# A change to a kernel

A Trainium2 kernel in Tile for eight cores. Each change is traced through the code before it is run; then its result is given, and at the end why.

## The inputs

From the reference program:

~~~python
D_MODEL = 1024
BATCH = 1
SEQ = 1024
DEPTH = 2
N_META = 16
ATT_HEAD_DIM = 64
ATT_HEADS = D_MODEL // ATT_HEAD_DIM
ATT_KV_HEADS = ATT_HEADS // 8
ATT_WIDTH = ATT_HEADS * ATT_HEAD_DIM
ATT_KV_WIDTH = ATT_KV_HEADS * ATT_HEAD_DIM
WINDOW = 128
ATT_BLOCK = 128
ROT_DIM = ATT_HEAD_DIM // 4
ROPE_THETA = 500000.0
M_HEADS = 4
M_V_DIM = D_MODEL // M_HEADS
M_QK_DIM = M_V_DIM // 2
M_WIDTH = M_HEADS * M_V_DIM
M_QK_WIDTH = M_HEADS * M_QK_DIM
CHUNK = 64
CONV_K = 4
MIX_WIDTH = ATT_WIDTH + M_WIDTH
SPLIT_SIZES = (ATT_WIDTH, ATT_KV_WIDTH, ATT_KV_WIDTH, ATT_WIDTH,
               M_QK_WIDTH, M_QK_WIDTH, M_WIDTH, M_HEADS, M_HEADS, M_WIDTH, M_WIDTH)
IN_WIDTH = sum(SPLIT_SIZES)
EPS = 1e-6
NEG = -1e30
kernel_name = "hymba_swa_sink_mlstm_hybrid"
_drawn_inputs = setup_float32
def setup_float32(seed: int = 0) -> dict:
    key = jax.random.key(0)
    ks = jax.random.split(key, 13)
    f32 = jnp.float32
    n = lambda k, shape, s: jax.random.normal(k, shape, f32) * s
    return {
        "x": n(ks[0], (BATCH, SEQ, D_MODEL), 1.0),
        "meta": n(ks[1], (N_META, D_MODEL), 1.0),
        "norm_g": 1.0 + n(ks[2], (DEPTH, D_MODEL), 0.02),
        "w_in": n(ks[3], (DEPTH, D_MODEL, IN_WIDTH), D_MODEL ** -0.5),
        "attn_q_norm_g": 1.0 + n(ks[4], (DEPTH, ATT_HEAD_DIM), 0.02),
        "attn_k_norm_g": 1.0 + n(ks[5], (DEPTH, ATT_HEAD_DIM), 0.02),
        "attn_sink": n(ks[6], (DEPTH, ATT_HEADS), 0.5),
        "mlstm_conv_w": n(ks[7], (DEPTH, CONV_K, 2 * M_QK_WIDTH), CONV_K ** -0.5),
        "mlstm_conv_b": n(ks[8], (DEPTH, 2 * M_QK_WIDTH), 0.02),
        "mlstm_b_i": n(ks[9], (DEPTH, M_HEADS), 0.1),
        "mlstm_b_f": jnp.linspace(3.0, 6.0, M_HEADS, dtype=f32)[None, :] + n(ks[10], (DEPTH, M_HEADS), 0.1),
        "mlstm_out_norm_g": 1.0 + n(ks[11], (DEPTH, M_WIDTH), 0.02),
        "w_out": n(ks[12], (DEPTH, MIX_WIDTH, D_MODEL), 0.5 * MIX_WIDTH ** -0.5),
    }
def setup_float32(seed=0):
    import zlib
    import numpy as np
    out = dict(_drawn_inputs(seed))
    spreads = {}
    factors = {'norm_g': 8.0,
     'attn_q_norm_g': 8.0,
     'attn_k_norm_g': 8.0,
     'attn_sink': 8.0,
     'mlstm_conv_b': 48.505,
     'mlstm_b_i': 64.0,
     'mlstm_out_norm_g': 8.0}
    for name, (base, spread) in spreads.items():
        noise = np.random.default_rng([zlib.crc32(name.encode()), seed]).standard_normal(out[name].shape)
        drawn = base * np.exp(spread * noise) if base else spread * noise
        out[name] = __import__('jax').numpy.asarray(drawn.astype(out[name].dtype))
    for name, factor in factors.items():
        out[name] = (out[name] * factor).astype(out[name].dtype)
    return out
def setup_inputs():
    return {k: jnp.asarray(v).astype(jnp.bfloat16) for k, v in setup_float32(0).items()}
~~~

## The kernel

This version passes the check below. Parts that the changes do not touch are left out, as marked.

~~~python
import math
import numpy as np
from concourse import mybir
import concourse.bass as bass
F = mybir.dt.float32
H = mybir.dt.float16
B = mybir.dt.bfloat16
U = mybir.dt.uint16
A = mybir.ActivationFunctionType
O = mybir.AluOpType
X = mybir.AxisListType.X
ET = mybir.EngineType
# ... lines 13 to 16 left out
NT = 9
WD = 273
FA, FB = 292, 258
GA, GB = 580, 514
GROUPS = ((0, 1, 2, 3, 4), (5, 6, 7, 8))
def input_shard_spec():
    return {}
def _consts():
# ... lines 25 to 27 left out
    mk = np.zeros((128, 2, WD), np.float32)
    mk[:, 0, 0:128], mk[:, 0, 128:256] = prev, own
    mk[:, 1, 16:144], mk[:, 1, 144:272] = prev, own
    mk0 = np.full((128, 2, WD), -1e30, np.float32)
    mk0[:, 0, 257:273] = own[:, 0:16]
    mk0[:, 1, 0:16] = own[:, 0:16]
    maskT = np.where(t[:, None] <= t[None, :], 1e30, -1e30).astype(np.float32)
# ... lines 35 to 38 left out
    rope = np.concatenate([c, c, -s, s], 1).astype(np.float32)
    rt = np.zeros((128, NT, 32), np.float32)
    rt[:16, 0] = rope[:16]
    for j in range(8):
        rt[:, j + 1] = rope[16 + 128 * j:16 + 128 * (j + 1)]
    oneh = np.zeros((8, 8), np.float32)
# ... lines 45 to 47 left out
    return mk, mk0, maskT, rt, oneh
def kernel(tc, ins, outs):
# ... lines 50 to 52 left out
    V, S, G, PE = nc.vector, nc.scalar, nc.gpsimd, nc.tensor
    D = nc.sync
    pid = nc.sync.partition_id()
    hp = pid // 2
    hf = pid % 2
    kvh = pid // 4
    mk_np, mk0_np, maskT_np, rt_np, oneh_np = _consts()
    def const(a, name, dt=None):
        return nc.inline_tensor(a.astype(dt) if dt else a, name=name)
    bf = ml_dtypes.bfloat16
    with tc.sbuf_pool(name="cst", bufs=1) as cp, tc.sbuf_pool(name="wk", bufs=2) as wp, \
            tc.psum_pool(name="ps", bufs=1) as pp:
        def ct(shape, dt, name):
            return cp.tile(shape, dt, name=name)
        def pa(shape, dt, name):
# ... lines 68 to 85 stand in the diff
        rcv = [ct([128, 8, FA], U, "rcvA"), ct([128, 8, FB], U, "rcvB")]
        wqk = rcv[0][:].rearrange("p a b -> p (a b)")[:, 0:1536].bitcast(B).rearrange("p (k c) -> p k c", k=8)
# ... lines 88 to 102 stand in the diff
                D.dma_start(Wo[l][:, 4 * q:4 * q + 4, :], wv[:, 4 * q:4 * q + 4, bass.ds(hf * 512, 512)])
        cw = ins["mlstm_conv_w"][:, :, :].rearrange("l t (s c) -> (l t) s c", s=2)
        cb = ins["mlstm_conv_b"][:, :].rearrange("l (s c) -> l s c", s=2)
        for s in range(2):
            D.dma_start(rows[16 + 8 * s:24 + 8 * s, :], cw[:, s, bass.ds(hp * 128, 128)])
        D.dma_start(rows[32:36, :], cb[:, :, bass.ds(hp * 128, 128)].rearrange("l s c -> (l s) c"))
# ... lines 109 to 138 stand in the diff
        V.tensor_copy(I16[:], Ibf[:])
        V.tensor_copy(I32[:], Ibf[:])
        ones = ct([128, 272], H, "ones")
        V.memset(ones[:], 1.0)
        onef = ct([128, 128], F, "onef")
        V.memset(onef[:], 1.0)
        neg = ct([128, 128], B, "neg")
# ... lines 146 to 150 left out
        shI = ct([16, 128], H, "shI")
        shJ = ct([16, 128], H, "shJ")
# ... lines 153 to 156 left out
        xT = ct([128, 8, 8, 128], B, "xT")
        xmT = ct([128, 8, 16], B, "xmT")
        Wlo = ct([128, 8, 192], H, "Wlo")
        W0h = W[0][:].bitcast(H)
        nxA = xn[:, 0:8 * GA].rearrange("p (r f) -> p r f", r=8)
        nxB = xn[:, 8 * GA:8 * (GA + GB)].rearrange("p (r f) -> p r f", r=8)
        nxv = (nxA.bitcast(H), nxB.bitcast(H))
        nxf = (nxA.bitcast(F), nxB.bitcast(F))
        kT = ct([128, 2, 1152], H, "kT")
        va = ct([128, NT, 64], H, "va")
        vm = ct([128, 128], H, "vm")
        xc = ct([128, 2, 1043], H, "xc")
        qk = ct([128, 2, 1040], H, "qk")
        vaug = ct([128, NT, 130], H, "vaug")
        qnb = [[ct([128, 7, 64], H, f"qn{l}{i}") for i in range(2)] for l in range(2)]
        C32 = ct([128, 129], F, "C32")
        C16 = ct([128, 129], H, "C16")
# ... lines 174 to 181 stand in the diff
        for i in range(2):
            G.memset(qnb[1][i][:], 0.0)
        def tn(j):
            return 16 if j == 0 else 128
# ... lines 186 to 249 stand in the diff
                for g in range(2):
                    for k in range(4):
                        PE.transpose(t[:, 4 * g + k, :], xo[:, g, 128 * k:128 * k + 128], Ibf[:])
                for k in range(4):
                    PE.transpose(m[:, k, :], xmo[:, 128 * k:128 * k + 128], Ibf[0:16, 0:16])
                S.copy(hT[:, :, 16:144], t[:, 0:4, :])
                S.copy(hT[:, :, 144:272], t[:, 4:8, :])
                S.copy(hT[:, :, 0:16], m[:])
            class Layer:
                pass
            def make(l):
                L = Layer()
                last = l == 1
                cc = 16.0 if last else 1.0
                Wx = W[1][:] if last else W0h
                gtk = wp.tile([128, 4, NT], F, name="gtk")
                rsT = wp.tile([128, 5, NT], F, name="rsT")
                rows_ = [None, None]
                carry = [None]
                st = {}
                def nl(j, k):
                    if not last:
                        return xmT[:, k, :] if j == 0 else xT[:, j - 1, k, :]
# ... lines 273 to 287 left out
                def scale(g):
                    js = GROUPS[g]
                    a, n = js[0], len(js)
                    if last:
                        v = nxf[g]
                        xi = 289 if g == 0 else 256
                        V.tensor_tensor(ssx[:, max(a, 1):a + n], v[:, 0::2, xi], v[:, 1::2, xi], O.add)
                        if g == 0:
                            V.tensor_tensor(ssx[:, 0:1], v[:, 0, 288:289], v[:, 1, 288:289], O.add)
                    ms = wp.tile([128, 8], F, name="ms")
                    r0 = wp.tile([128, 8], F, name="r0")
                    V.tensor_scalar(ms[:, 0:n], ssx[:, a:a + n], 1.0 / 1024, 1e-6, O.mult, O.add)
                    G.tensor_tensor(r0[:, 0:n], ms[:, 0:n], nhalf[:, 0:n], O.pow)
                    r16 = wp.tile([128, 8], H, name="r16")
                    V.tensor_scalar(r16[:, 0:n], r0[:, 0:n], cc, None, O.mult)
                    V.tensor_scalar(rsT[:, 0, a:a + n], r0[:, 0:n], cc, None, O.mult)
                    V.tensor_scalar(rsT[:, 1, a:a + n], r0[:, 0:n], cc / 2, None, O.mult)
                    V.tensor_scalar(rsT[:, 2, a:a + n], ms[:, 0:n], 1e-6 / cc ** 2, None, O.mult)
                    V.scalar_tensor_tensor(rsT[:, 3, a:a + n], ms[:, 0:n], 128.0 / cc, r0[:, 0:n], O.mult, O.mult)
                    V.tensor_scalar(rsT[:, 4, a:a + n], r0[:, 0:n], cc / 256, None, O.mult)
                    for js2 in ((0, 1, 2), (3, 4)) if g == 0 else (js,):
                        w = sum(tn(j) for j in js2)
                        b0 = c0(js2[0])
                        t = pb([128, 512], F, "rsb")
                        for j in js2:
                            o = c0(j) - b0
                            PE.matmul(t[:, o:o + tn(j)], r16[:, j - a:j - a + 1].to_broadcast([128, 128]), I16[:, 0:tn(j)], start=True, stop=True)
                        V.tensor_copy(rsB[:, b0:b0 + w], t[:, 0:w])
                def gates(g):
                    js = GROUPS[g]
                    a, n = js[0], len(js)
                    gp = pb([128, 5, 2], F, "gp")
                    for j in js:
                        for k in range(8):
                            PE.matmul(gp[0:tn(j), j - a, :], nl(j, k), Wif[l][:, k, :], start=k == 0, stop=k == 7)
                    if g == 0:
                        V.memset(gsb[:, 0, 0:1], -1e30)
                        V.memset(gsb[:, 1, 0:1], 60.0)
                        V.tensor_scalar(gsb[0:16, :, 0], gp[0:16, 0, :], rsT[0:16, 0, 0:1], None, O.mult)
                        V.tensor_tensor(gsb[:, :, 1:5], gp[:, 1:5, :].rearrange("p j s -> p s j"),
                                        rsT[:, 0, 1:5].unsqueeze(1).to_broadcast([128, 2, 4]), O.mult)
                    else:
# ... lines 330 to 335 stand in the diff
                        return wp.tile([128, n], dt, name=name, tag={"Mr": "nax", "aw": "xf"}.get(name, name), bufs=bufs)
                    xf = gt("xf")
                    V.tensor_scalar(xf[:], gr[:, 1, :], biff[:, l, 1:2], None, O.add)
                    nax = gt("nax")
                    V.scalar_tensor_tensor(nax[:], xf[:], -1.0, xf[:], O.mult, O.min)
                    S.activation(nax[:], nax[:], A.Exp)
                    S.activation(nax[:], nax[:], A.Ln, bias=1.0)
                    V.scalar_tensor_tensor(xf[:], xf[:], 0.0, nax[:], O.min, O.subtract)
                    Fc = gt("Fc")
                    V.tensor_tensor_scan(Fc[:], xf[:], zf[:], 0.0, O.add, O.add)
                    Gs = gt("Gs")
# ... lines 347 to 352 stand in the diff
                    gxs = wp.tile([1, 32], F, name="gxs", bufs=1)
                    V.tensor_copy(gxs[:], gx[0:1, 0:32])
                    rr = wp.tile([1, 128], F, name="rr")
                    V.memset(rr[:], 0.0)
                    init = 0.0
                    if g == 1:
                        V.tensor_copy(rr[0:1, 0:1], carry[0][0:1, 5:6])
# ... lines 360 to 365 stand in the diff
                    Mr = gt("Mr")
                    V.tensor_tensor_scan(Mr[:], Gs[:], Gs[:], rc[:, 0:1], O.max, O.max)
                    nM = gt("nM", bufs=2)
                    V.tensor_scalar(nM[:], Mr[:], -1.0, None, O.mult)
                    tk = wp.tile([128, 3, 128], F, name="tk", bufs=1)
                    G.tensor_scalar(tk[:, 0, :], Gs[:], LNLAM, None, O.add)
                    bw = gt("bw", 1)
                    V.tensor_scalar(bw[:], Mr[:, 127:128], -1.0, LNLAM, O.mult, O.add)
                    S.activation(tk[:, 1, :], Gs[:], A.Exp, bias=bw[:, 0:1])
                    V.tensor_tensor(Fc[:], nM[:], Fc[:], O.subtract)
                    V.tensor_scalar(Fc[:], Fc[:], THR, 80.0, O.add, O.min)
                    S.activation(tk[:, 2, :], Fc[:], A.Exp)
                    aw = gt("aw")
                    S.activation(aw[:], Mr[:], A.Exp, bias=rc[:, 0:1], scale=-1.0)
                    a16 = gt("a16", 128, H, 2)
# ... lines 381 to 386 stand in the diff
                    PE.matmul(gk[:, 3, :], onef[:], dd[:], start=True, stop=True)
                    V.tensor_copy(gtk[:, :, a:a + n], gk[:, :, 0:n])
                    rows_[g] = (nM, a16)
                def conv_in(p, s):
                    w = 272 if p == 0 else 256
                    b0 = c0(0 if p == 0 else 2 * p + 1)
                    z = pa([128, 272], F, "zcv")
# ... lines 394 to 401 left out
                def conv_out(p, s):
                    w = 272 if p == 0 else 256
                    b0 = c0(0 if p == 0 else 2 * p + 1)
                    z = pa([128, 272], F, "zcv2")
# ... lines 406 to 409 left out
                    S.activation(th[:, 0:w], z[:, 0:w], A.Tanh, scale=0.5)
                    V.scalar_tensor_tensor(qk[:, s, b0:b0 + w], th[:, 0:w], 1.0, z[:, 0:w], O.add, O.mult)
                def zq(j):
                    T = tn(j)
                    z = pa([128, 256], F, "zq")
                    for k in range(8):
                        PE.matmul(z[0:T, :], nl(j, k), Wx[:, k, 0:256], start=k == 0, stop=k == 7 and last, skip_group_check=True)
                        if not last:
                            PE.matmul(z[0:T, 0:192], nl(j, k), Wlo[:, k, :], start=False, stop=k == 7, skip_group_check=True)
                    z3 = z[0:T, 0:192].rearrange("p (h d) -> p h d", d=64)
                    sq = wp.tile([128, 3, 64], F, name="sqq", bufs=1)
                    S.activation(sq[0:T], z3, A.Square)
                    qg = wp.tile([128, 3, 64], F, name="qg")
                    V.tensor_tensor(qg[0:T], z3, gq2[0:T, l], O.mult)
                    S.activation(va[0:T, j, :], z[0:T, 192:256], A.Copy, scale=rsT[0:T, 0, j:j + 1])
# ... lines 425 to 427 left out
                    G.tensor_scalar(rs[0:T, 0:3], ss[0:T, 0:3], 1.0 / 64, rsT[0:T, 2, j:j + 1], O.mult, O.add)
                    rs2 = wp.tile([128, 4], F, name="rsq2")
                    G.tensor_tensor(rs2[0:T, 0:3], rs[0:T, 0:3], nhalf[0:T, 0:3], O.pow)
                    cosb = rope[0:T, j, 0:16].unsqueeze(1).to_broadcast([T, 3, 16])
                    ra = wp.tile([128, 3, 16], F, name="ra")
                    rb = wp.tile([128, 3, 16], F, name="rb2")
                    G.tensor_tensor(ra[0:T], qg[0:T, :, 0:16], cosb, O.mult)
# ... lines 435 to 440 stand in the diff
                        V.tensor_tensor(qn[0:T, 0:5:2, :], qg[0:T], rsb, O.mult)
                    else:
                        n32 = wp.tile([128, 3, 64], F, name="n32")
                        V.tensor_tensor(n32[0:T], qg[0:T], rsb, O.mult)
# ... lines 445 to 451 stand in the diff
                    for k in range(8):
                        PE.matmul(z[0:T, :], nl(j, k), Wx[:, k, 256:768], start=k == 0, stop=k == 7)
                    skip = last and j == 0
                    if not skip:
                        th = wp.tile([128, 384], F, name="thg")
                        S.activation(th[0:T], z[0:T, 0:384], A.Tanh, scale=rsT[0:T, 1, j:j + 1])
                    S.activation(vaug[0:T, j, 0:128], z[0:T, 384:512], A.Copy, scale=rsT[0:T, 0, j:j + 1])
                    if skip:
                        return
                    ga = wp.tile([128, 256], H, name="ga", bufs=3)
                    gmm = wp.tile([128, 128], H, name="gmm", bufs=4)
                    V.scalar_tensor_tensor(ga[0:T], th[0:T, 0:256], 1.0, z[0:T, 0:256], O.add, O.mult)
                    V.scalar_tensor_tensor(gmm[0:T], th[0:T, 256:384], 1.0, ga[0:T, 128:256], O.add, O.mult)
                    st[j].update(ga=ga, gm=gmm)
                def qkT(j):
                    T = tn(j)
                    qn = qnb[l][j % 2]
                    nt = 3 if last else 4
                    t = pb([128, 4, 128], H, "qkt")
                    for i in range(nt):
                        o = 2 * i if i < 3 else 5
                        PE.transpose(t[:, i, 0:T], qn[0:T, o:o + 2, :].rearrange("p h d -> p (h d)"), I16[0:T, 0:T])
                    qT = wp.tile([128, 2, 128], H, name="qT")
                    S.copy(qT[:, :, 0:T], t[:, 0:2, 0:T])
                    V.tensor_copy(kT[:, 0:nt - 2, 128 * j:128 * j + T], t[:, 2:nt, 0:T])
# ... lines 477 to 482 left out
                def scores(j):
# ... lines 484 to 490 left out
                        s = pp.tile([128, WD], F, name="S", tag="S", bufs=2)
# ... lines 492 to 509 left out
                def PT(j):
                    T = tn(j)
                    c = slice(c0(j), c0(j) + T)
                    t = pb([128, 6, 128], H, "pt")
                    if j < 8:
                        PE.transpose(t[0:T, 5, :], qk[:, 1, c], I16[:])
                        kw = wp.tile([128, 128], H, name="kw", bufs=3)
                        S.activation(kw[0:T], t[0:T, 5, :], A.Copy, scale=gtk[0:T, 1, j:j + 1])
                        st[j]["kw"] = kw
                    if last and j == 0:
                        return
                    P = st[j]["P"]
                    PE.transpose(t[:, 4, 0:T], P[0:T, 161:289], I16[0:T, 0:T])
                    pt = wp.tile([128, 5, 128], H, name="ptS")
                    if j > 0:
                        for i, o in enumerate((0, 128, 289, 417)):
                            PE.transpose(t[:, i, :], P[:, o:o + 128], I16[:])
                        V.tensor_copy(pt[:], t[:, 0:5, :])
                    else:
                        V.tensor_copy(pt[:, 4, 0:T], t[:, 4, 0:T])
                    st[j]["pt"] = pt
                def pv(j):
# ... lines 532 to 545 left out
                def ml1(j):
                    if last and j == 0:
                        return
                    T = tn(j)
                    c = slice(c0(j), c0(j) + T)
                    g = 0 if j < 5 else 1
                    nM, a16 = rows_[g]
                    i = j - 5 * g
                    m = pb([128, 3, 128], F, "m")
                    PE.matmul(m[0:T, 1, 0:T], I32[:, i:i + 1].to_broadcast([128, T]), nM[:, 0:T], start=True, stop=True)
                    PE.matmul(m[0:T, 0, 0:T], qk[:, 1, c], qk[:, 0, c], start=True, stop=True)
                    if j > 0:
                        PE.matmul(m[:, 2, 0:T], I16[:, i:i + 1].to_broadcast([128, 128]), a16[:, 0:T], start=True, stop=True)
                    ar = wp.tile([128, 128], F, name="ar")
                    V.scalar_tensor_tensor(ar[0:T, 0:T], m[0:T, 1, 0:T], gtk[0:T, 0, j:j + 1], maskT[0:T, 0:T], O.add, O.min)
                    S.activation(ar[0:T, 0:T], ar[0:T, 0:T], A.Exp)
                    es = wp.tile([128, 128], H, name="es")
                    V.tensor_tensor(es[0:T, 0:T], ar[0:T, 0:T], m[0:T, 0, 0:T], O.mult)
                    st[j]["es"] = es
                    if j > 0:
                        qa = wp.tile([128, 128], H, name="qa")
                        V.tensor_tensor(qa[:], qk[:, 0, c], m[:, 2, :], O.mult)
                        st[j]["qa"] = qa
                def ml2(j):
                    T = tn(j)
                    if not (last and j == 0):
# ... lines 572 to 580 left out
                        jk = wp.tile([128, 128], F, name="jk", bufs=1)
# ... lines 582 to 589 left out
                    if j < 8:
# ... lines 591 to 596 left out
                        G.tensor_copy(C16[:], C32[:])
                def yT(j):
                    if last and j == 0:
                        return
                    T = tn(j)
                    y = st[j]["y"]
                    t = pb([128, 2, 128], H, "yt")
                    for i in range(2):
                        PE.transpose(t[:, i, 0:T], y[0:T, i, :], I16[0:T, 0:T])
                    if j < 5:
                        v = snd[0][:].bitcast(H)[:, :, 0:288].rearrange("p s (c t) -> p s c t", c=2)
                    else:
                        v = snd[1][:].bitcast(H)[:, :, 0:256].rearrange("p s (c t) -> p s c t", c=2)
                    if j == 0:
                        for i in range(2):
                            V.tensor_copy(v[:, :, i, 0:16], t[:, i, 0:16].unsqueeze(1).to_broadcast([128, 8, 16]))
                    else:
                        a, o = (j - 1, 16) if j < 5 else (j - 5, 0)
                        for i in range(2):
                            V.tensor_copy(v[:, 2 * a + i, :, o:o + 128], t[:])
                def a2a(g):
                    tile_mesh_alltoall_device(tc, rcv[g][:], snd[g][:], replica_groups=RG, stream=f"a2a{l}{g}")
# ... lines 619 to 625 stand in the diff
                    V.tensor_tensor(ssum[:, :, 0:nt], rf[:, 0::2, q0:q0 + nt], rf[:, 1::2, q0:q0 + nt], O.add)
                    V.tensor_scalar(ssum[:, :, 0:nt], ssum[:, :, 0:nt], 1.0 / 256, 1e-6, O.mult, O.add)
# ... lines 628 to 633 stand in the diff
                    lo = xo_ if last else 0
                    for b in range(2):
                        rb = pa([128, 2, 144], F, "rbm")
                        for i in range(2):
                            hd = 2 * b + i
                            if lo < xo_:
                                PE.matmul(rb[:, i, 0:16], rsm[:, hd, 0:1].to_broadcast([128, 128]), I32[:, 0:16], start=True, stop=True)
                            PE.matmul(rb[:, i, xo_:wid], rsm[:, hd, nt - 1:nt].to_broadcast([128, 128]), I32[:], start=True, stop=True)
                        for i in range(2):
                            for q in range(2):
                                k = 4 * b + 2 * i + q
                                V.scalar_tensor_tensor(mix[:, k, lo:wid], rh[:, k, wid + lo:2 * wid], cols[:, 36 + 8 * l + k:37 + 8 * l + k],
# ... lines 646 to 654 stand in the diff
                        pay = wp.tile([128, GA if g == 0 else GB], U, name="pay", tag="pay", bufs=1)
                        sq = wp.tile([128, 4, 144], F, name="sqh", bufs=1)
                        ph = pay[:, 0:4 * nw].bitcast(H).rearrange("p (k t) -> p k t", k=4)
                        for b in range(2):
                            y = pa([128, 2, 144], F, "yo")
# ... lines 660 to 663 left out
                            hv = hT[:, 2 * b:2 * b + 2, hs]
                            V.scalar_tensor_tensor(hv, y[:, :, 0:nw], 64.0, hv, O.mult, O.add)
                            S.activation(sq[:, 2 * b:2 * b + 2, 0:nw], hv, A.Square)
                            V.tensor_tensor(ph[:, 2 * b:2 * b + 2, :], hv, gh[:, 2 * b:2 * b + 2].unsqueeze(2).to_broadcast([128, 2, nw]), O.mult)
                        ex[g] = (pay, sq)
# ... lines 669 to 674 stand in the diff
                        eo = xT[:].rearrange("p a k t -> p (a k t)")[:, 4096 * g:4096 * g + 4096].rearrange("p (r d) -> p r d", r=8)
                        tile_mesh_allgather_device(tc, eo, po[:], "R P F -> S P R F", replica_groups=RG, stream=f"ago{g}")
                        ov = outs[0][0, 512 * g:512 * g + 512, :].rearrange("(a p) (h d) -> p a h d", p=128, h=2)
                        ev = eo.rearrange("p (a h) d -> p a h d", h=2)
                        for h in range(2):
                            D.dma_start(ov[:, :, h, :], ev[:, :, h, :])
                def op_c(g):
                    pay, sq = ex[g]
                    n = 2 if g == 0 else 1
                    t = pb([128, 2], F, "ssh")
                    for i in range(n):
                        o = 16 * i if g == 0 else 0
                        for k in range(4):
                            PE.matmul(t[:, i:i + 1], sq[:, k, o:o + 128], onef[:, 0:1], start=k == 0, stop=k == 3)
                    q0 = 288 if g == 0 else 256
                    V.tensor_copy(pay[:].bitcast(F)[:, q0:q0 + n], t[:, 0:n])
                    dst = nxA if g == 0 else nxB
                    tile_mesh_allgather_device(tc, dst, pay[:], "R P F -> S P R F", replica_groups=RG, stream=f"agh{g}")
                def h_tok(g):
                    o = 16 if g == 0 else 144
                    t = pa([128, 4, 128], F, "ht")
# ... lines 696 to 721 stand in the diff
                    if i < NT:
# ... lines 723 to 768 stand in the diff
            L1.op_a(1)
            L1.op_b(1)
~~~

## The check

Each version is built for the chip and then run in the instruction-level simulator with its race detector on. The run must end, and the outputs must be finite and agree with the reference within bounds. A version can fail by a data race, a semaphore race, a deadlock, NaN or inf, wrong values, a read of memory that it has not written, or a refusal by the build. The simulator fills memory that was never written with NaN and refuses most reads of bytes that still belong to an earlier tile. Tile gives a tile its slot at its first write; tiles of one tag take their slots in the order in which the code first writes them, while other ready work may be reordered; a deadlock over slots is found when the kernel is built. The race detector takes semaphore waits and drains, with what follows from them, as order. Queue order serves between TensorE's matmuls and transposes, except in the row-tile case below; on another engine it does not order a compute instruction's write after an earlier compute instruction's read, whatever the distance. It also counts as data races, when nothing orders them, two engines on one PSUM bank and 32-partition quadrant, reads included; two matmuls from different row tiles of one tiling mode into one bank and quadrant; and two Pool instructions in which different Q7 cores both read or both write the same 16 partitions, the cores being counted from each operand's start partition. A wait on an engine's compute instruction covers its earlier compute instructions. Most reads of SBUF or PSUM bytes last written under another tensor's name are refused, padding included.

## Change 1, to the kernel above

~~~diff
--- before.py
+++ after.py
@@ -68,18 +68,20 @@
             return pp.tile(shape, dt, name=name, tag="A", bufs=3)
         def pb(shape, dt, name):
             return pp.tile(shape, dt, name=name, tag="B", bufs=3)
+        NR = 56
+        rows = ct([NR, 128], B, "rows")
         Ibf = ct([128, 128], B, "Ibf")
-        S.dma_start(Ibf[:], const(np.eye(128), "c_ibf", bf)[:, :])
         xm = ct([16, 1024], B, "xm")
-        S.dma_start(xm[:], ins["meta"][:, :])
         xn = ct([128, 8 * (GA + GB)], U, "xn")
         xtok = xn[:, 0:8192].bitcast(B).rearrange("p (j d) -> p j d", j=8)
-        NR = 56
-        rows = ct([NR, 128], B, "rows")
+        xd = ins["x"][0].rearrange("(j p) d -> p j d", p=128)
+        S.dma_start(Ibf[:], const(np.eye(128), "c_ibf", bf)[:, :])
+        S.dma_start(xtok[:, 0, :], xd[:, 0, :])
         S.dma_start(rows[0:16, :], ins["norm_g"][:, :].rearrange("l (k p) -> (l k) p", p=128))
-        for j in range(8):
-            S.dma_start(xtok[:, j, :], ins["x"][0, 128 * j:128 * j + 128, :])
         S.dma_start(rows[36:52, :], ins["mlstm_out_norm_g"][:, :].rearrange("l (k p) -> (l k) p", p=128))
+        S.dma_start(xm[:], ins["meta"][:, :])
+        for j, n in ((1, 1), (2, 2), (4, 2), (6, 2)):
+            S.dma_start(xtok[:, j:j + n, :], xd[:, j:j + n, :])
         W = [ct([128, 8, 1024], B, f"W{l}") for l in range(2)]
         Wif8 = [ct([128, 8, 8], B, f"Wif8{l}") for l in range(2)]
         snd = [ct([128, 8, FA], U, "sndA"), ct([128, 8, FB], U, "sndB")]
@@ -88,15 +90,16 @@
         sB = snd[1][:].rearrange("p a b -> p (a b)").bitcast(B)
         xo, xmo = sB[:, 0:1024].rearrange("p (g d) -> p g d", g=2), sB[0:16, 1024:1536]
         Wo = [ct([128, 16, 512], B, f"Wo{l}") for l in range(2)]
-        def load_w(l):
+        def load_w(l, part):
             wv = ins["w_in"][l].rearrange("(k p) c -> p k c", p=128)
-            D.dma_start(Wif8[l][:], wv[:, :, 4352:4360])
             for (o, n, d) in ((pid * 128, 128, 0), (1024 + kvh * 64, 64, 128), (1152 + kvh * 64, 64, 192),
                               (2304 + hp * 128, 128, 768), (2816 + hp * 128, 128, 896),
                               (1280 + pid * 128, 128, 256), (5384 + pid * 128, 128, 384),
-                              (4360 + pid * 128, 128, 512), (3328 + pid * 128, 128, 640)):
+                              (4360 + pid * 128, 128, 512), (3328 + pid * 128, 128, 640))[part]:
                 dst = wqk if l == 0 and d < 192 else W[l][:]
                 D.dma_start(dst[:, :, d:d + n], wv[:, :, bass.ds(o, n)])
+        def load_if(l):
+            D.dma_start(Wif8[l][:], ins["w_in"][l].rearrange("(k p) c -> p k c", p=128)[:, :, 4352:4360])
         def load_wo(l):
             wv = ins["w_out"][l].rearrange("(k p) c -> p k c", p=128)
             for q in range(4):
@@ -109,30 +112,31 @@
         D.dma_start(rows[52:56, :], ins["norm_g"][1, bass.ds(hf * 512, 512)].rearrange("(k p) -> k p", p=128))
         oneh = ct([128, 8], F, "oneh")
         D.dma_start(oneh[:], const(oneh_np, "c_oneh")[bass.ds(pid, 1), :].squeeze(0).partition_broadcast(128))
-        load_w(0)
-        gqk = ct([128, 2, 2, 64], B, "gqk")
-        S.dma_start(gqk[:, :, 0, :], ins["attn_q_norm_g"][:, :].partition_broadcast(128))
-        S.dma_start(gqk[:, :, 1, :], ins["attn_k_norm_g"][:, :].partition_broadcast(128))
-        rope = ct([128, NT, 32], F, "rope")
-        maskT = ct([128, 128], F, "maskT")
-        mk = ct([128, 2, 2, WD], B, "mk")
-        mk0 = ct([128, 2, WD], B, "mk0")
-        S.dma_start(rope[:], const(rt_np, "c_rope")[:, :, :])
-        S.dma_start(maskT[:], const(maskT_np, "c_maskT")[:, :])
-        mkd = const(mk_np, "c_mk", bf)
-        for l in range(2):
-            S.dma_start(mk[:, l], mkd[:, :, :])
-        S.dma_start(mk0[:], const(mk0_np, "c_mk0", bf)[:, :, :])
-        sinkb = ct([128, 2, 2], B, "sinkb")
-        D.dma_start(sinkb[:], ins["attn_sink"][:, bass.ds(pid * 2, 2)].partition_broadcast(128))
+        load_if(0)
+        load_w(0, slice(0, 4))
         bif = ct([128, 2, 2], B, "bif")
         D.dma_start(bif[:, :, 0:1], ins["mlstm_b_i"][:, bass.ds(hp, 1)].partition_broadcast(128))
         D.dma_start(bif[:, :, 1:2], ins["mlstm_b_f"][:, bass.ds(hp, 1)].partition_broadcast(128))
+        load_w(0, slice(4, 6))
+        gqk = ct([128, 2, 2, 64], B, "gqk")
+        D.dma_start(gqk[:, :, 0, :], ins["attn_q_norm_g"][:, :].partition_broadcast(128))
+        D.dma_start(gqk[:, :, 1, :], ins["attn_k_norm_g"][:, :].partition_broadcast(128))
+        rope = ct([128, NT, 32], F, "rope")
+        D.dma_start(rope[:], const(rt_np, "c_rope")[:, :, :])
+        load_w(0, slice(6, 9))
+        maskT = ct([128, 128], F, "maskT")
+        mks = ct([128, 3, 2, WD], B, "mks")
+        mk, mk0 = mks[:, 0:2], mks[:, 2]
+        D.dma_start(mks[:], const(np.stack([mk_np, mk_np, mk0_np], 1), "c_mk", bf)[:, :, :, :])
+        sinkb = ct([128, 2, 2], B, "sinkb")
+        D.dma_start(sinkb[:], ins["attn_sink"][:, bass.ds(pid * 2, 2)].partition_broadcast(128))
+        D.dma_start(maskT[:], const(maskT_np, "c_maskT")[:, :])
         for g in range(2):
             D.dma_start(xo[:, g, :], ins["x"][0, bass.ds(512 * g + hp * 128, 128), bass.ds(hf * 512, 512)])
         D.dma_start(xmo, ins["meta"][:, bass.ds(hf * 512, 512)])
         load_wo(0)
-        load_w(1)
+        load_if(1)
+        load_w(1, slice(0, 9))
         load_wo(1)
         I16 = ct([128, 128], H, "I16")
         I32 = ct([128, 128], F, "I32")
@@ -174,8 +178,9 @@
         gsb = ct([128, 2, 128], F, "gsb")
         ssx = ct([128, NT], F, "ssx")
         rsB = ct([128, 1040], H, "rsB")
-        for t_, v_ in ((kT, 0.0), (va, 0.0), (vm, 0.0), (gsb, 0.0), (ssx, 1.0)):
-            V.memset(t_[:], v_)
+        V.memset(ssx[:], 1.0)
+        for t_, v_ in ((va, 0.0), (vm, 0.0), (gsb, 0.0), (kT, 0.0)):
+            G.memset(t_[:], v_)
         G.memset(snd[0][:], 0)
         G.memset(xc[:, :, 0:3], 0.0)
         G.memset(vaug[:, :, 128:130], 1.0)
@@ -186,64 +191,78 @@
         def c0(j):
             return 0 if j == 0 else 16 + 128 * (j - 1)
         with tc.manual_schedule(engines={ET.PE}):
+            def sqx(j):
+                jk = wp.tile([128, 1152], B, name="jkx", tag="mixm", bufs=1)[:, 0:1024]
+                S.activation(jk, xtok[:, j, :], A.Square, accum_out=ssx[:, j + 1:j + 2])
+            def xpose(j):
+                xps = pa([128, 8, 128], B, "xps")
+                for k in range(8):
+                    PE.transpose(xps[:, k, :], xtok[:, j, k * 128:(k + 1) * 128], Ibf[:])
+                V.tensor_copy(xT[:, j], xps[:])
             V.tensor_copy(shI[:, 96:112], Ibf[0:16, 0:16])
             V.tensor_copy(shJ[:, 112:128], Ibf[0:16, 0:16])
+            xpose(0)
+            sqx(0)
             cps = pb([128, NR], B, "cps")
             PE.transpose(cps[:], rows[:], Ibf[0:NR, 0:NR])
             cols = ct([128, NR], F, "cols")
             V.tensor_copy(cols[:], cps[:])
             gb16 = ct([128, 8], B, "gb16")
             V.tensor_copy(gb16[:], cps[:, 0:8])
-            gh = ct([128, 4], F, "gh")
-            V.tensor_scalar(gh[:], cols[:, 52:56], 1.0 / 16, None, O.mult)
             xmp = pb([128, 8, 16], B, "xmp")
             for k in range(8):
                 PE.transpose(xmp[:, k, :], xm[:, k * 128:(k + 1) * 128], Ibf[0:16, 0:16])
             V.tensor_copy(xmT[:], xmp[:])
             jk = wp.tile([128, 1152], B, name="jkx", tag="mixm", bufs=1)[:, 0:1024]
             S.activation(jk[0:16], xm[:], A.Square, accum_out=ssx[0:16, 0:1])
-            for j in range(8):
-                xps = pa([128, 8, 128], B, "xps")
-                for k in range(8):
-                    PE.transpose(xps[:, k, :], xtok[:, j, k * 128:(k + 1) * 128], Ibf[:])
-                V.tensor_copy(xT[:, j], xps[:])
-                jk = wp.tile([128, 1152], B, name="jkx", tag="mixm", bufs=1)[:, 0:1024]
-                S.activation(jk, xtok[:, j, :], A.Square, accum_out=ssx[:, j + 1:j + 2])
-            Wif = []
-            for l in range(2):
+            Wif = [ct([128, 8, 2], H, f"wif{l}") for l in range(2)]
+            def make_if(l):
                 tmp = wp.tile([128, 16, 4], F, name="wiftmp", bufs=1)
                 V.tensor_tensor(tmp[:].rearrange("p (k s) h -> p k (s h)", s=2), Wif8[l][:],
                                 oneh[:].unsqueeze(1).to_broadcast([128, 8, 8]), O.mult)
                 wf = wp.tile([128, 8, 2], F, name="wff", bufs=1)
                 V.tensor_reduce(wf[:].rearrange("p k s -> p (k s)"), tmp[:], X, O.add)
-                wb = ct([128, 8, 2], H, f"wif{l}")
                 if l == 0:
-                    V.tensor_tensor(wb[:], wf[:], cols[:, 0:8].unsqueeze(2).to_broadcast([128, 8, 2]), O.mult)
+                    V.tensor_tensor(Wif[l][:], wf[:], cols[:, 0:8].unsqueeze(2).to_broadcast([128, 8, 2]), O.mult)
                 else:
-                    V.tensor_copy(wb[:], wf[:])
-                Wif.append(wb)
-            V.tensor_tensor(W0h[:, :, 0:192], wqk, gb16[:].unsqueeze(2).to_broadcast([128, 8, 192]), O.mult)
-            for k in range(8):
-                V.scalar_tensor_tensor(Wlo[:, k, :], wqk[:, k, :], cols[:, k:k + 1], W0h[:, k, 0:192], O.mult, O.subtract)
-            for i, (d, n) in enumerate(((192, 64), (768, 128), (896, 128), (256, 128), (384, 128), (512, 128), (640, 128))):
-                e = G if i in (2, 4, 6) else V
-                e.tensor_tensor(W0h[:, :, d:d + n], W[0][:, :, d:d + n], gb16[:].unsqueeze(2).to_broadcast([128, 8, n]), O.mult)
-            gq2 = ct([128, 2, 3, 64], F, "gq2")
-            V.tensor_scalar(gq2[:, :, 0, :], gqk[:, :, 0, :], 0.125, None, O.mult)
-            V.tensor_scalar(gq2[:, :, 1, :], gqk[:, :, 0, :], 0.125, None, O.mult)
-            V.tensor_copy(gq2[:, :, 2, :], gqk[:, :, 1, :])
-            biff = ct([128, 2, 2], F, "biff")
-            V.tensor_copy(biff[:], bif[:])
-            V.tensor_copy(mk[:, :, 0, 256:257], sinkb[:, :, 0:1])
-            V.tensor_copy(mk[:, :, 1, 272:273], sinkb[:, :, 1:2])
-            V.tensor_copy(mk0[:, 0, 256:257], sinkb[:, 0, 0:1])
-            V.tensor_copy(mk0[:, 1, 272:273], sinkb[:, 0, 1:2])
+                    V.tensor_copy(Wif[l][:], wf[:])
+            def scale_w(e, d, n):
+                e.tensor_tensor(W0h[:, :, d:d + n], (wqk if d == 0 else W[0][:])[:, :, d:d + n],
+                                gb16[:].unsqueeze(2).to_broadcast([128, 8, n]), O.mult)
+            make_if(0)
+            for j in range(1, 4):
+                xpose(j)
+                sqx(j)
+            scale_w(V, 0, 192)
             diag = ct([128, 2, 2, 5, 128], H, "diag")
-            for l in range(2):
+            def make_diag(l):
                 for s in range(2):
                     for t in range(5):
                         c = 16 + 8 * s + 4 * l + t if t < 4 else 32 + 2 * l + s
                         G.tensor_scalar(diag[:, l, s, t, :], I16[:], cols[:, c:c + 1], 1.0, O.mult, O.mult)
+            gq2 = ct([128, 2, 3, 64], F, "gq2")
+            biff = ct([128, 2, 2], F, "biff")
+            gh = ct([128, 4], F, "gh")
+            def prep_a():
+                for k in range(8):
+                    V.scalar_tensor_tensor(Wlo[:, k, :], wqk[:, k, :], cols[:, k:k + 1], W0h[:, k, 0:192], O.mult, O.subtract)
+                scale_w(V, 192, 64)
+                scale_w(V, 768, 128)
+                scale_w(G, 896, 128)
+                make_diag(0)
+                V.tensor_scalar(gq2[:, :, 0, :], gqk[:, :, 0, :], 0.125, None, O.mult)
+                V.tensor_scalar(gq2[:, :, 1, :], gqk[:, :, 0, :], 0.125, None, O.mult)
+                V.tensor_copy(gq2[:, :, 2, :], gqk[:, :, 1, :])
+            def prep_b():
+                scale_w(V, 256, 128)
+                scale_w(G, 384, 128)
+                scale_w(V, 512, 128)
+                scale_w(V, 640, 128)
+            def prep_c():
+                V.tensor_copy(mk[:, :, 0, 256:257], sinkb[:, :, 0:1])
+                V.tensor_copy(mk[:, :, 1, 272:273], sinkb[:, :, 1:2])
+                V.tensor_copy(mk0[:, 0, 256:257], sinkb[:, 0, 0:1])
+                V.tensor_copy(mk0[:, 1, 272:273], sinkb[:, 0, 1:2])
             def own_x():
                 t = pa([128, 8, 128], B, "xop")
                 m = pb([128, 4, 16], B, "xmop")
@@ -330,6 +349,8 @@
                         V.tensor_tensor(gsb[:, :, 0:4], gp[:, 0:4, :].rearrange("p j s -> p s j"),
                                         rsT[:, 0, 5:9].unsqueeze(1).to_broadcast([128, 2, 4]), O.mult)
                     gr = pb([128, 2, 128], F, "gr")
+                    gst = {}
+                    L.gst = gst
                     PE.transpose(gr[:, 0, :], gsb[:, 0, :], I32[:])
                     PE.transpose(gr[:, 1, :], gsb[:, 1, :], I32[:])
                     def gt(name, n=128, dt=F, bufs=1):
@@ -347,6 +368,11 @@
                     V.scalar_tensor_tensor(Gs[:], gr[:, 0, :], biff[:, l, 0:1], Fc[:], O.add, O.subtract)
                     gm = gt("gmx", 1)
                     V.tensor_reduce(gm[:], Gs[:], X, O.max)
+                    gst.update(Fc=Fc, Gs=Gs, gm=gm, gt=gt)
+                def gates2(g):
+                    a, n = GROUPS[g][0], len(GROUPS[g])
+                    gst = L.gst
+                    Fc, Gs, gm, gt = gst["Fc"], gst["Gs"], gst["gm"], gst["gt"]
                     gx = pb([128, 64], F, "gx")
                     PE.matmul(gx[0:1, 0:16], gm[:], I32[:, 0:16], start=True, stop=True)
                     PE.matmul(gx[0:1, 16:32], Fc[:, 127:128], I32[:, 0:16], start=True, stop=True)
@@ -360,6 +386,12 @@
                         init = rr[0:1, 0:1]
                     V.tensor_tensor_scan(rr[0:1, 1:n + 1], gxs[0:1, 0:n], gxs[0:1, 16:16 + n], init, O.max, O.add)
                     carry[0] = rr
+                    gst.update(rr=rr)
+                def gates3(g):
+                    a, n = GROUPS[g][0], len(GROUPS[g])
+                    gst = L.gst
+                    Fc, Gs, gt, rr = gst["Fc"], gst["Gs"], gst["gt"], gst["rr"]
+                    gx = pb([128, 64], F, "gx2")
                     PE.matmul(gx[:, 32:33], rr[:], I32[0:1, 0:1], start=True, stop=True)
                     rc = gt("rc", 1)
                     V.tensor_copy(rc[:], gx[:, 32:33])
@@ -381,6 +413,11 @@
                     V.tensor_copy(a16[:], aw[:])
                     dd = gt("dd", 16)
                     V.tensor_scalar(dd[:], I32[:, 0:16], aw[:, 127:128], None, O.mult)
+                    gst.update(tk=tk, dd=dd, nM=nM, a16=a16)
+                def gates4(g):
+                    a, n = GROUPS[g][0], len(GROUPS[g])
+                    gst = L.gst
+                    tk, dd, nM, a16 = gst["tk"], gst["dd"], gst["nM"], gst["a16"]
                     gk = pb([128, 4, 16], F, "gk")
                     for i in range(3):
                         PE.matmul(gk[:, i, :], tk[:, i, :], I32[:, 0:16], start=True, stop=True)
@@ -435,6 +472,10 @@
                     G.tensor_tensor(rb[0:T, :, 0:8], qg[0:T, :, 8:16], rope[0:T, j, 16:24].unsqueeze(1).to_broadcast([T, 3, 8]), O.mult)
                     G.tensor_tensor(rb[0:T, :, 8:16], qg[0:T, :, 0:8], rope[0:T, j, 24:32].unsqueeze(1).to_broadcast([T, 3, 8]), O.mult)
                     G.tensor_tensor(qg[0:T, :, 0:16], ra[0:T], rb[0:T], O.add)
+                    st[j] = dict(qg=qg, rs2=rs2)
+                def zq2(j):
+                    T = tn(j)
+                    qg, rs2 = st[j]["qg"], st[j]["rs2"]
                     qn = qnb[l][j % 2]
                     rsb = rs2[0:T, 0:3].unsqueeze(2).to_broadcast([T, 3, 64])
                     if last:
@@ -445,7 +486,6 @@
                         S.copy(qn[0:T, 0:5:2, :], n32[0:T])
                         G.tensor_tensor(qn[0:T, 1:6:2, :], n32[0:T], qn[0:T, 0:5:2, :], O.subtract)
                         G.tensor_copy(qn[0:T, 6, :], qn[0:T, 4, :])
-                    st[j] = {}
                 def zg(j):
                     T = tn(j)
                     z = pa([128, 512], F, "zg")
@@ -619,7 +659,6 @@
                 ex = {}
                 def op_a(g):
                     rf = rcv[g][:].bitcast(F)
-                    rh = rcv[g][:].bitcast(H)
                     nt = 2 if g == 0 else 1
                     q0 = 144 if g == 0 else 128
                     ssum = wp.tile([128, 4, 2], F, name="ssum")
@@ -628,6 +667,11 @@
                     rsm = wp.tile([128, 4, 2], F, name="rsm")
                     i0 = nt - 1 if last else 0
                     G.tensor_tensor(rsm[:, :, i0:nt], ssum[:, :, i0:nt], nhalf[:, 0:4 * (nt - i0)].rearrange("p (a b) -> p a b", a=4), O.pow)
+                    ex[g] = rsm
+                def op_m(g):
+                    rsm = ex[g]
+                    rh = rcv[g][:].bitcast(H)
+                    nt = 2 if g == 0 else 1
                     mix = wp.tile([128, 8, 144], H, name="mixm", tag="mixm", bufs=1)
                     xo_ = 16 if g == 0 else 0
                     wid = xo_ + 128
@@ -646,9 +690,12 @@
                                                        rb[:, i, lo:wid], O.mult, O.mult)
                     ex[g] = (rh, mix, lo, wid)
                 def op_b(g):
-                    rh, mix, lo, wid = ex[g]
+                    if not last:
+                        rh, mix, lo, wid = ex[g]
+                    else:
+                        rh, lo, wid = rcv[g][:].bitcast(H), 16 - 16 * g, 144 - 16 * g
                     def mkk(k):
-                        return rh[:, k, lo:wid] if k < 8 else mix[:, k - 8, lo:wid]
+                        return rh[:, k, lo:wid] if k < 8 else ex[g][1][:, k - 8, lo:wid]
                     if not last:
                         hs = slice(0, 144) if g == 0 else slice(144, 272)
                         nw = wid
@@ -669,6 +716,8 @@
                     else:
                         y = pa([128, 512], F, "yf")
                         for k in range(16):
+                            if k == 8:
+                                op_m(g)
                             PE.matmul(y[:], mkk(k), Wo[1][:, k, :], start=k == 0, stop=k == 15)
                         po = wp.tile([128, 512], B, name="po")
                         V.scalar_tensor_tensor(po[:], y[:], 64.0, htok[:, g, :], O.mult, O.add)
@@ -696,26 +745,35 @@
                     for k in range(4):
                         PE.transpose(t[:, k, :], hT[:, k, o:o + 128], I32[:])
                     S.copy(htok[:, g, :].rearrange("p (k t) -> p k t", k=4), t[:])
-                for f in (scale, gates, conv_in, conv_out, zq, zg, qkT, scores, PT, pv, ml1, ml2, yT, a2a, op_a, op_b, op_c, h_tok):
+                for f in (scale, gates, gates2, gates3, gates4, a2a, op_a, op_m, op_b, op_c, h_tok):
                     setattr(L, f.__name__, f)
-                def it(i, mid=None):
+                def it(i, *hooks):
+                    hooks = dict(hooks)
+                    def at(n):
+                        for f in hooks.get(n, ()):
+                            f()
                     pairs = {0: ((0, 0), (0, 1)), 2: ((1, 0),), 3: ((1, 1),), 5: ((2, 0), (2, 1)), 6: ((3, 0),), 7: ((3, 1),)}.get(i, ())
                     if i < NT:
                         zq(i)
                     if i >= 2:
                         ml2(i - 2)
+                    at(0)
                     if 1 <= i <= NT:
                         scores(i - 1)
-                    if mid:
-                        mid()
                     for q in pairs:
                         conv_in(*q)
+                    at(1)
                     if i < NT:
                         zg(i)
+                        zq2(i)
+                    at(2)
+                    if i == NT:
+                        ml1(i - 1)
+                    if 1 <= i <= NT:
+                        PT(i - 1)
                     for q in pairs:
                         conv_out(*q)
-                    if 1 <= i <= NT:
-                        PT(i - 1)
+                    if 1 <= i < NT:
                         ml1(i - 1)
                     if i >= 2:
                         yT(i - 2)
@@ -723,46 +781,52 @@
                         qkT(i)
                     if 1 <= i <= NT:
                         pv(i - 1)
+                    at(3)
                 L.it = it
                 return L
             L0, L1 = make(0), make(1)
+            def c(f, *a):
+                return lambda: f(*a)
+            xpose(4)
             L0.scale(0)
+            V.tensor_copy(biff[:], bif[:])
             L0.gates(0)
-            L0.scale(1)
-            L0.it(0)
-            L0.it(1)
-            own_x()
-            L0.it(2)
-            L0.gates(1)
-            for i in range(3, 7):
-                L0.it(i)
+            prep_a()
+            for j in range(5, 8):
+                xpose(j)
+            for j in range(4, 8):
+                sqx(j)
+            prep_b()
+            prep_c()
+            L0.it(0, (0, [c(L0.gates2, 0)]), (2, [c(L0.gates3, 0)]), (3, [c(L0.scale, 1)]))
+            L0.it(1, (1, [c(L0.gates4, 0)]), (3, [own_x]))
+            V.tensor_scalar(gh[:], cols[:, 52:56], 1.0 / 16, None, O.mult)
+            make_diag(1)
+            L0.it(2, (3, [c(make_if, 1)]))
+            L0.it(3, (1, [c(L0.gates, 1)]))
+            L0.it(4, (1, [c(L0.gates2, 1)]), (3, [c(L0.gates3, 1)]))
+            L0.it(5, (2, [c(L0.gates4, 1)]))
+            L0.it(6)
             L0.a2a(0)
-            L0.it(7)
-            L0.op_a(0)
-            L0.it(8, lambda: L0.op_b(0))
-            L0.op_c(0)
+            L0.it(7, (2, [c(L0.op_a, 0)]), (3, [c(L0.op_m, 0)]))
+            L0.it(8, (1, [c(L0.op_b, 0)]), (2, [c(L0.op_c, 0)]))
             L0.it(9)
             L0.it(10)
             L0.a2a(1)
             L1.scale(0)
             L1.gates(0)
-            L1.it(0)
-            L0.op_a(1)
-            L1.it(1, lambda: L0.op_b(1))
-            L0.op_c(1)
-            L1.it(2)
-            L1.h_tok(0)
-            L1.it(3)
-            L1.h_tok(1)
+            L1.it(0, (1, [c(L1.gates2, 0)]), (2, [c(L1.gates3, 0), c(L0.op_a, 1)]))
+            L1.it(1, (0, [c(L0.op_m, 1)]), (1, [c(L1.gates4, 0), c(L0.op_b, 1)]), (2, [c(L0.op_c, 1)]))
+            L1.it(2, (1, [c(L1.h_tok, 0)]))
+            L1.it(3, (1, [c(L1.h_tok, 1)]))
             L1.it(4)
             L1.scale(1)
             L1.gates(1)
-            L1.it(5)
-            L1.it(6)
+            L1.it(5, (1, [c(L1.gates2, 1)]), (3, [c(L1.gates3, 1)]))
+            L1.it(6, (2, [c(L1.gates4, 1)]))
             L1.a2a(0)
-            L1.it(7)
-            L1.op_a(0)
-            L1.it(8, lambda: L1.op_b(0))
+            L1.it(7, (2, [c(L1.op_a, 0)]))
+            L1.it(8, (1, [c(L1.op_b, 0)]))
             L1.it(9)
             L1.it(10)
             L1.a2a(1)
~~~

### Trace

1. Hunks in order.
 - DMA issue: `rows` is allocated earlier. `x` is loaded through the view `xd` in pieces (0,1), (1,1), (2,2), (4,2), (6,2).
 - `load_w(l, part)` is sliced and `load_if` split out. The `gqk`, `rope`, mask and `maskT` loads move to `D`. `mk` and `mk0` become views of one tile `mks`.
 - Memsets of `va`, `vm`, `gsb`, `kT` move to `G`.
 - The prologue is cut into `sqx`, `xpose`, `make_if`, `scale_w`, `make_diag`, `prep_a/b/c`.
 - `gates` is split in four through `L.gst`, with a new PSUM tile `gx2` (tag B).
 - `zq` is split into `zq` and `zq2`, with values held in `st[j]`.
 - `op_a` is split into `op_a` and `op_m`. In the last layer `op_m` runs inside the `y` accumulation.
 - `it` gets hooks, and `PT` moves ahead of `conv_out`. The driver is rewritten.

2. Does the input load cover `xtok`? `xd` is [128, 8, 1024] with row `128*j+p` at `[p, j]`, the old mapping. The pieces cover j = 0, 1, 2–3, 4–5, 6–7. `rows` still gets 0:16 and 36:52 from `S`, and 16:32, 32:36 and 52:56 from `D`, so all 56 rows exist before `PE.transpose(cps[:], rows[:], ...)`.

3. Weight parts: `slice(0,4)`, `(4,6)`, `(6,9)` take all nine entries for layer 0, and `slice(0,9)` takes them for layer 1. The destinations d = 0, 128, 192, 768, 896, 256, 384, 512, 640 tile 0..1024. For layer 0, d = 0 and 128 go to `wqk`.
 `scale_w(V,0,192)` reads `wqk[:, :, 0:192]`. The other calls (192/64, 768, 896, 256, 384, 512, 640) read `W[0]` and write the same bytes through `W0h`, elementwise with equal width. Every column is scaled exactly once. `Wlo` reads `W0h[:, k, 0:192]` after that scale, and `wqk` (inside `rcv[0]`) is read for the last time in `prep_a`, long before `a2a(0)` fills `rcv[0]`.

4. `mks`: `np.stack([mk_np, mk_np, mk0_np], 1)` is [128, 3, 2, 273], equal to the tile. `mk = mks[:, 0:2]` is [128,2,2,273] and `mk0 = mks[:, 2]` is [128,2,273], the old shapes. `mk[:, :, 0, 256:257]` is [128,2,1], equal to `sinkb[:, :, 0:1]`. The reads in `scores` are in left-out lines; slicing a view is already done with `wqk[:, k, :]`. The bytes are 3·1092 = 3276 per partition, as before. No space is added.

5. Are `ssx` and `rsB` ready when read? `sqx(j)` writes column j+1. Before `L0.scale(0)`, which reads `ssx[:, 0:5]`, come the meta square and `sqx(0)` to `sqx(3)`: columns 0 to 4. `scale(1)` reads 5:9 at the end of `it(0)`, after `sqx(4..7)`. `V.memset(ssx[:], 1.0)` stands before all of them, covering rows 16 and up of column 0.
 `rsB` for tiles 5–8 is first needed by `conv_in(2, s)` in `it(5)`, later than `scale(1)`. `L0.gates(0)` reads `xT[:, 0..3]`, from `xpose(0..3)`, and `Wif[0]`, from `make_if(0)`. `biff` is copied just before `gates(0)`, the whole [128,2,2]. Group 1's gates run in `it(3)`, after `xpose(4..7)`.

6. The moved memsets: `gsb` is zeroed on `G`, then partly written on `V` in `gates`. Both name the same tile, so the dependence is tracked. Targets are SBUF, which GpSimd may write, and all start at partition 0, so each core keeps its own partitions.

7. The gates split. Are the dictionary and slots right across groups? `gates(g)` sets `L.gst` anew. Layer 0: `gates(0)` before `it(0)`; `gates2`, `gates3` in `it(0)`; `gates4` in `it(1)`; only then `gates(1)` in `it(3)`, with 2 and 3 in `it(4)` and 4 in `it(5)`. Layer 1 keeps the same succession, `gates(1)` coming after `it(4)` and `gates4(0)` in `it(1)`. No dictionary is replaced while live.
 Single-slot tags: group 0's `aw` (tag `xf`) has its last reader in `dd`, inside `gates3(0)`, ahead of the next `xf`. `Mr` on `nax` likewise ends in `gates3`. `tk` and `dd` end in `gates4(0)`, before `gates3(1)`. `Fc` and `Gs` end in `gates3`. `nM` has two slots; layer 1's first takes the one last read in layer 0's `ml1(4)`.
 `gx2` has only column 32 written, and `rc` reads only `gx[:, 32:33]`. `gxs` reads 0:32 of the first `gx`, which two matmuls wrote. `carry[0]` is group 0's `rr`, still in one of two slots.

8. Who needs `gates4`? `PT(0)` reads `gtk[0:T, 1, 0]` and `ml1(0)` reads `rows_[0]`, both in `it(1)` after hook 1, where `gates4(0)` runs. For group 1, `ml1(5)` and `PT(5)` are in `it(6)`, and `gates4(1)` is hook 2 of `it(5)`. Layer 1 has it at `it(1)` hook 1 and `it(6)` hook 2, the latter ahead of `PT(5)` in the same call. Nothing reads early.

9. Does `PT` before `conv_out` read an unwritten `qk`? `PT(j)` runs in `it(j+1)`. Pair 0 (tiles 0–2) is complete in `it(0)`; pair 1 (3, 4) by the end of `it(3)`, with `PT(3)` in `it(4)`; pair 2 (5, 6) in `it(5)`, with `PT(5)` in `it(6)`; pair 3 (7, 8) by `it(7)`, with `PT(7)` in `it(8)`. At i = 9 `ml1(8)` goes before `PT(8)`; neither uses the other's result. `qkT(i)` follows `zq2(i)`.

10. `zq2` reads `qg` and `rs2` from `st[j]`, each tag with two slots, before `zq(j+1)`. `zg` then updates the dictionary that `zq` made. `scores` adds `P` a call later.

11. `op_m` inside `y`. `y` holds one of three A slots, and two `rb` tiles take the others. Could the fixed TensorE order close a cycle? `rb` is emptied by the vector multiply into `mix`, which needs `rh`, `cols` and `rb` only, not `y`. Older A tiles, such as the `zq` of `it(8)`, are emptied by ScalarE and VectorE work that needs no later matmul. `mix` (tag `mixm`, one slot) follows the previous `mix`, whose readers are earlier matmuls.
 `start=True` of `rb` clears bits only in its own bank, as the Trainium skill's PSUM page says of the zero region, and `y` occupies another. `ex[g][1]` is read from k = 8, right after `op_m` sets the tuple. The replaced bounds 16−16g and 144−16g give (16,144) and (0,128), equal to the old `lo` and `wid`.

12. B tiles: `gp`, `gr`, `gx`, `gx2`, `gk`, `ssh`, `rsb` are each emptied without waiting for a later TensorE instruction. `gx2` needs `rr`, which comes from the earlier `gx`. No slot cycle appears.

13. Other moved reads: `own_x` reads `xo` in `snd[1]` after `it(1)`, and `yT(5)` writes there in `it(7)`. `gh` is set after `it(1)` and used by `op_b(0)` in `it(8)`. `make_diag(1)` and `make_if(1)` come before layer 1. `L0.op_b(1)` in `L1.it(1)` precedes `h_tok(1)` in `it(3)`, and `op_c(1)` precedes `L1.scale(1)`. The collectives keep their order.

14. Nothing found fails. The riskiest new access is the `op_m` matmuls between the halves of `y`; `pa(..., bufs=3)` with separate banks closes it. What remains open is the left-out `scores` use of `mk`. The forecast is that the check will be passed.

Verdict before the run: it passes the check (chance of passing: 86 in 100).

### Result

The version passed the check.

## Why change 1 passed

A near version read memory that it had not written, or went out of bounds:

~~~text
concourse.bass_interp.WorkerFailure: Worker process crashed during simulation: 1 (exit code 1), 2 (exit code 1), 3 (exit code 1), 4 (exit code 1), 5 (exit code 1), 6 (exit code 1), 7 (exit code 1), 8 (exit code 1)
Worker 1 raised RuntimeError: Attempt to read data for sbuf tensor biff_307 (id: 69) accessed memory that's uninitialized
(The other workers' errors are in this exception's `raised`, and on stderr.)
~~~

From that version to this one:

~~~diff
--- before.py
+++ after.py
@@ -251,5 +251,4 @@
                 scale_w(G, 896, 128)
                 make_diag(0)
-                V.tensor_copy(biff[:], bif[:])
                 V.tensor_scalar(gq2[:, :, 0, :], gqk[:, :, 0, :], 0.125, None, O.mult)
                 V.tensor_scalar(gq2[:, :, 1, :], gqk[:, :, 0, :], 0.125, None, O.mult)
@@ -791,4 +790,5 @@
             xpose(4)
             L0.scale(0)
+            V.tensor_copy(biff[:], bif[:])
             L0.gates(0)
             prep_a()
~~~

The change moves the fill of `biff` out of the old prologue block, where `V.tensor_copy(biff[:], bif[:])` ran well before `L0.gates(0)`. Once the preparation is cut into `prep_a`, `prep_b` and `prep_c`, and `prep_a()` is called only after `L0.gates(0)`, the copy must not go into `prep_a` with its neighbours.

`gates` reads the tile at once: `V.tensor_scalar(xf[:], gr[:, 1, :], biff[:, l, 1:2], None, O.add)`, and later `biff[:, l, 0:1]` when it forms `Gs`.

This version puts `V.tensor_copy(biff[:], bif[:])` between `L0.scale(0)` and `L0.gates(0)`. The copy covers the whole [128, 2, 2] tile, so layer 1 is served too. Its source `bif` is filled by two `D.dma_start` calls, columns 0:1 and 1:2, both issued earlier in the code.

The near version had the copy inside `prep_a`, after `make_diag(0)`. Its run stopped with "Attempt to read data for sbuf tensor biff_307 ... uninitialized". Tile orders a reader after writes that the code has already made; a write coded after the read becomes a later write, and cannot supply that read. The message states the refusal; the order comes from the code.

On a chip. No chip run of this version is shown, and a pass in the simulator leaves that open.

The trace in hindsight. The forecast was right. Step 5 decided it: "`biff` is copied just before `gates(0)`, the whole [128,2,2]". That is the line by which the near version differs. The last step nevertheless ranked the `op_m` matmuls inside `y` as the riskiest new access, and gave `biff` no weight there.

Step 11's "`start=True` of `rb` clears bits only in its own bank" stands, since `y` and `rb` are live PSUM tiles and two live tiles never share a bank. Step 12's slot argument for tag B is a general claim, which the passing build settles. The left-out `scores` use of `mk`, named open in step 14, is settled by the pass too. Step 10's "`zg` then updates the dictionary" has the order reversed if it places `zg` after `zq2`: `it` calls `zg(i)` and then `zq2(i)`. This is harmless, because `st[j].update(ga=ga, gm=gmm)` leaves `qg` and `rs2` in place.

To carry over. When a prologue is cut into helpers called later, check for each tile a helper fills that no earlier call reads the part it fills; here `biff` had to be copied before `L0.gates(0)`, not in `prep_a`.
